# A change to a kernel

A Trainium2 kernel in raw Bass. Each change is traced through the code before it is run; then its result is given, and at the end why.

## The inputs

From the reference program:

~~~python
D_MODEL = 1024
BATCH = 1
SEQ = 1024
DEPTH = 2
DEC_BATCH = 8
DEC_SEQ = 1
PAST_LEN = 8192
PAGE_SIZE = 128
D_MIX = D_MODEL
S5_WIDTH = D_MIX // 4
S5_GROUP = 16
S5_GROUPS = S5_WIDTH // S5_GROUP
S5_STATE = 64
S5_DT_MIN = 1e-3
S5_DT_MAX = 1e-1
MLA_HEADS = 8
MLA_NOPE = 64
MLA_ROPE = 32
MLA_V = 64
MLA_WIDTH = MLA_HEADS * MLA_V
MLA_Q_LORA = D_MODEL // 4
MLA_KV_LORA = D_MODEL // 8
MLA_SCALE = (MLA_NOPE + MLA_ROPE) ** -0.5
ROPE_THETA = 10000.0
GLA_HEADS = 4
GLA_WIDTH = D_MIX - S5_WIDTH - MLA_WIDTH
GLA_DV = GLA_WIDTH // GLA_HEADS
GLA_DK = GLA_DV // 2
GLA_GATE_RANK = 16
GLA_GATE_NORM = 16.0
GLA_CHUNK = 64
D_FF = 11 * D_MODEL // 4
CONV_W = 3
QBLOCK = 128
RMS_EPS = 1e-6
NEG_INF = -1e30
IN_SPLITS = (S5_WIDTH, MLA_Q_LORA, MLA_KV_LORA, MLA_ROPE, GLA_HEADS * GLA_DK, GLA_HEADS * GLA_DK, GLA_WIDTH, GLA_GATE_RANK, GLA_WIDTH)
D_IN = sum(IN_SPLITS)
kernel_name = 'hymba_style_s5_mla_gla_convglu_step'
~~~

The reference program's inputs, by name, type and shape:

~~~text
x_prompt: float32 [1, 1024, 1024]
x_sample: float32 [8, 1, 1024]
cache_mla_ckv: float32 [2, 640, 128, 128]
cache_mla_krope: float32 [2, 640, 128, 32]
page_table: int32 [8, 64]
state_s5: float32 [2, 8, 16, 64, 2]
state_gla: float32 [2, 8, 4, 32, 64]
state_ffn_conv: float32 [2, 8, 2, 2816]
norm_mix_g: float32 [2, 1024]
w_in: float32 [2, 1024, 1456]
s5_a_re: float32 [2, 16, 64]
s5_a_im: float32 [2, 16, 64]
s5_log_dt: float32 [2, 16]
s5_b_re: float32 [2, 16, 64, 16]
s5_b_im: float32 [2, 16, 64, 16]
s5_c_re: float32 [2, 16, 16, 64]
s5_c_im: float32 [2, 16, 16, 64]
s5_d: float32 [2, 256]
s5_w_glu: float32 [2, 256, 256]
s5_b_glu: float32 [2, 256]
mla_q_norm_g: float32 [2, 256]
mla_w_qb: float32 [2, 256, 768]
mla_kv_norm_g: float32 [2, 128]
mla_w_uk: float32 [2, 128, 8, 64]
mla_w_uv: float32 [2, 128, 8, 64]
gla_w_gate: float32 [2, 16, 128]
gla_b_gate: float32 [2, 128]
gla_norm_g: float32 [2, 256]
w_out: float32 [2, 1024, 1024]
norm_ffn_g: float32 [2, 1024]
w_ffn_in: float32 [2, 1024, 5632]
ffn_conv_w: float32 [2, 3, 2816]
ffn_conv_b: float32 [2, 2816]
w_ffn_out: float32 [2, 2816, 1024]
norm_final_g: float32 [1024]
~~~

## The kernel

This version passes the check below. Parts that the changes do not touch are left out, as marked.

~~~python
import math
import concourse.bass as bass
from concourse import mybir
F32 = mybir.dt.float32
F32R = mybir.dt.float32r
I32 = mybir.dt.int32
U32 = mybir.dt.uint32
ALU = mybir.AluOpType
ACT = mybir.ActivationFunctionType
AX = mybir.AxisListType.X
P = 128
D_MODEL = 1024
SEQ = 1024
# ... lines 14 to 17 left out
TOKENS = SEQ + SAMPLES
# ... lines 19 to 25 left out
HEADS, NOPE, ROPE, V_DIM, LATENT, Q_LORA = 8, 64, 32, 64, 128, 256
MLA_SCALE = (NOPE + ROPE) ** -0.5
# ... lines 28 to 30 left out
FT = D_FF // P
EPS = 1e-6
NEG = -1e30
QT = SEQ // P
# ... lines 35 to 53 left out
    def __init__(self, eng, sem, base=0):
        self.eng, self.sem, self.base, self.n = eng, sem, base, 0
# ... lines 56 to 62 left out
class Trunk:
    def __init__(self, nc, I, O, scratch):
        self.nc, self.I, self.O, self.scratch = nc, I, O, scratch
# ... lines 66 to 72 left out
        at = lambda name, shape, word, dt=F32R: nc.alloc_sbuf_tensor_at(name, shape, dt, offset=base + 4 * word)
        two = lambda name, shape, words: [at(f"{name}{i}", shape, w) for i, w in enumerate(words)]
# ... lines 75 to 104 left out
    def sem(self, name):
        s = self.nc.alloc_semaphore(name)
        self.sems.append(s)
        return s
# ... lines 109 to 124 left out
        last = None
# ... lines 126 to 133 left out
        last = None
# ... lines 135 to 146 left out
    def setup(self):
        nc, I, ps, xT, hc, big, vec, cst, idx_f = self.nc, self.I, self.ps, self.xT, self.hc, self.big, self.vec, self.cst, self.idx_f
# ... lines 149 to 165 left out
        with nc.Block() as block:
# ... lines 167 to 199 left out
            def _(act):
                def squares(half, k):
                    cols = slice(512 * half, 512 if half == 0 else TOKENS)
# ... lines 203 to 222 left out
            def _(dve):
# ... lines 224 to 226 left out
                def indices():
# ... lines 228 to 231 left out
                    s.link(dve.tensor_tensor(picked, picked, self.C("page_of").unsqueeze(1).to_broadcast([P, pages // PAGES_GATHER, PAGES_GATHER]), ALU.mult))
# ... lines 233 to 239 left out
                def add(half, k):
                    cols = slice(512 * half, 512 if half == 0 else TOKENS)
# ... lines 242 to 254 left out
    def project(self):
        nc, ps, xT, hc, rstd, wring, s5par = self.nc, self.ps, self.xT, self.hc, self.rstd, self.wring, self.s5par
        L, T, V, C = self.of_layer, self.T, self.V, self.C
# ... lines 258 to 276 left out
        tiles = [(9, [(C_CQ, P, 0)]), (10, [(C_CQ + P, P, 0)]), (11, [(C_CKV, P, 0)]),
                 (12, [(C_KPE, ROPE, q * ROPE) for q in range(4)]),
# ... lines 279 to 309 left out
        b256 = lambda a: a.unsqueeze(2).to_broadcast([P, S5_GROUPS, S5_CH])
        sg, nsg = C("sign"), C("nsign")
        with nc.Block() as block:
            @block.gpsimd
            def _(pool):
                rows = L("s5_a_re").rearrange("g p -> p g"), L("s5_a_im").rearrange("g p -> p g")
                par_in = {"LR": rows[0], "LI": rows[1]}
# ... lines 317 to 558 left out
    def s5_gla(self):
# ... lines 560 to 650 left out
        at = [0]
# ... lines 652 to 655 left out
        S = [take(256) for _ in range(RING)]
# ... lines 657 to 668 left out
        with nc.Block() as block:
            @block.sync
            def _(sp):
# ... lines 672 to 689 left out
                for m in range(2):
                    rows = sy[m * P:(m + 1) * P]
                    sp.dma_start(yT[:, m, 0:SEQ].rearrange("p (t k) -> p t k", t=S5_STEP), rows[:, :, SAMPLES:YW]).then_inc(b_yt, 16)
                    sp.dma_start(yT[:, m, SEQ:TOKENS], rows[:, 0, 0:SAMPLES]).then_inc(b_yt, 16)
# ... lines 694 to 719 left out
            def _(pe):
# ... lines 721 to 803 left out
                def first(n):
                    if n >= 1:
                        pe.wait_ge(c_attm, n)
                    for h in range(GLA_HEADS):
                        rows = slice(32 * h, 32 * h + 32)
                        pe.matmul(ps[:, 2 + h, 0:P], ke[rows, n * P:(n + 1) * P], qe[rows, n * P:(n + 1) * P],
# ... lines 810 to 952 left out
            def _(dve):
# ... lines 954 to 959 left out
                for j in range(S5_LEVELS):
# ... lines 961 to 963 left out
                    re, im = (par(f"{part}{S5_LOG + j}").unsqueeze(2).to_broadcast([P, 16, n]) for part in "CS")
# ... lines 965 to 975 left out
                s.link(dve.tensor_copy(d3, par("rho").unsqueeze(2).to_broadcast([P, 16, S5_CHUNKS])))
# ... lines 977 to 1000 left out
                b8 = lambda x: x.unsqueeze(2).to_broadcast([P, 16, SAMPLES])
# ... lines 1002 to 1024 left out
                b64 = lambda t: t.unsqueeze(2).to_broadcast([P, 8, 64])
# ... lines 1026 to 1028 left out
                        gs.link(TS(qs[:, 0:64:9], T(2)[:, SEQ:TOKENS], SC, None, ALU.mult))
                        dve.wait_ge(c_in, 16)
                        gs.link(TT(s0, s0, b64(E[:, SEQ:TOKENS]), ALU.mult))
                    elif part == 1:
                        dve.wait_ge(c_vb, 64)
                        gs.link(TT(vb, vb, b64(T(3)[:, SEQ:TOKENS]), ALU.mult))
                    else:
                        TT(s0, s0, vb, ALU.add).then_inc(c_sn, 1)
                def residual(m):
                    dve.wait_ge(b_yt, 64)
                    STT(yT[:, m, 0:SEQ].rearrange("p (t k) -> p t k", t=S5_STEP),
                        T(m)[:, 0:SEQ].rearrange("p (k t) -> p t k", t=S5_STEP), V(V_D + m),
                        yT[:, m, 0:SEQ].rearrange("p (t k) -> p t k", t=S5_STEP), ALU.mult, ALU.add).then_inc(b_du, 1)
                    STT(yT[:, m, SEQ:TOKENS], T(m)[:, SEQ:TOKENS], V(V_D + m), yT[:, m, SEQ:TOKENS], ALU.mult, ALU.add).then_inc(b_du, 1)
                def gated(m):
                    dve.wait_ge(b_sg, m + 1)
                    TT(hc[:, m, 0:SEQ].rearrange("p (k t) -> p t k", t=S5_STEP), yT[:, m, 0:SEQ].rearrange("p (t k) -> p t k", t=S5_STEP),
                       sgm[:, m, 0:SEQ].rearrange("p (t k) -> p t k", t=S5_STEP), ALU.mult)
                    TT(hc[:, m, SEQ:TOKENS], yT[:, m, SEQ:TOKENS], sgm[:, m, SEQ:TOKENS], ALU.mult)
                def front(n):
                    dve.wait_ge(c_att, 4 * n + 4)
                    if n >= 2:
                        dve.wait_ge(c_o, n - 1)
                    TT(attm[n % 2], ps[:, 2:6, 0:P], gmask.unsqueeze(1).to_broadcast([P, 4, P]),
                       ALU.mult).then_inc(c_attm, 1)
                    dve.wait_ge(c_prod, n + 1)
                    for z in range(2):
                        c = 2 * n + z
                        end = c * GLA_CHUNK + GLA_CHUNK - 1
                        STT(S[(c + 1) % RING], S[c % RING], E[:, end:end + 1], ps[:, z, 256 * (n % 2):256 * (n % 2) + 256],
                            ALU.mult, ALU.add).then_inc(c_st, 1)
                        dve.wait_ge(c_st, c + 2)
                def variance(n):
                    w = P if n < NB else SAMPLES
                    sn = st[0:w, 4 * (n % 2):4 * (n % 2) + 4]
                    if n >= 2:
                        dve.wait_ge(c_on, n - 1)
                    dve.wait_ge(c_oc, n + 1)
                    gs.link(dve.tensor_reduce(sn, sq[0:w].rearrange("p (h v) -> p h v", h=4), AX, ALU.add))
                    TS(sn, sn, EPS, None, ALU.add).then_inc(c_var, 1)
                def normalize(n):
                    w = P if n < NB else SAMPLES
                    o4 = osb[n % 2][0:w].rearrange("p (h v) -> p h v", h=4)
                    sn = st[0:w, 4 * (n % 2):4 * (n % 2) + 4]
                    dve.wait_ge(c_sd, n + 1)
                    gs.link(dve.reciprocal(sn, sn))
                    TT(o4, o4, sn.unsqueeze(2).to_broadcast([w, 4, 64]), ALU.mult).then_inc(c_on, 1)
                def finish(n):
                    dve.wait_ge(c_ot, n + 1)
                    dve.wait_ge(c_silu, 2)
                    w = P if n < NB else SAMPLES
                    for m in range(2):
                        last = STT(hc[:, 6 + m, n * P:n * P + w], ps[:, 6 + n % 2, 256 + m * P:256 + m * P + w], V(V_GN + m), T(6 + m)[:, n * P:n * P + w],
                                   ALU.mult, ALU.mult)
                    last.then_inc(c_fin, 1)
                front(0)
                for n in range(NB):
                    if n + 1 < NB:
                        front(n + 1)
                    if n >= 1:
                        finish(n - 1)
                    variance(n)
                    normalize(n)
                    if n in (1, 2):
                        residual(n - 1)
                    if 3 <= n <= 5:
                        sample(n - 3)
                finish(NB - 1)
                gated(0)
                variance(NB)
                normalize(NB)
                gated(1)
                finish(NB)
    def mla_prompt(self):
        nc, ps, hc, rstd, big = self.nc, self.ps, self.hc, self.rstd, self.big
        L, T, V, C, W = self.of_layer, self.T, self.V, self.C, self.W
        ident, ones, swap, causal = C("ident", P), C("ones"), C("rope_swap"), C("causal")
        d_tab = self.sem("d_tab")
        d_sq = self.sem("d_sq")
        d_ss = self.sem("d_ss")
# ... lines 1109 to 1114 stand in the diff
        d_tre = self.sem("d_tre")
        d_kp = self.sem("d_kp")
        d_out = self.sem("d_out")
        e_w = [self.sem(f"e_w{i}") for i in range(2)]
        e_wv = self.sem("e_wv")
        e_ax = self.sem("e_ax")
        e_xa = self.sem("e_xa")
        e_xd = self.sem("e_xd")
        e_vm = self.sem("e_vm")
        e_va = self.sem("e_va")
        e_vd = self.sem("e_vd")
        e_s = self.sem("e_s")
        e_nb = self.sem("e_nb")
        e_p = self.sem("e_p")
        e_r = self.sem("e_r")
        e_t = self.sem("e_t")
        e_te = self.sem("e_te")
        e_ta = self.sem("e_ta")
        e_rt = self.sem("e_rt")
        e_o = self.sem("e_o")
        e_oe = self.sem("e_oe")
        e_dve = self.sem("e_dve")
        e_idx = self.sem("e_idx")
        self.first_k, self.first_r = nc.alloc_semaphore("first_k"), nc.alloc_semaphore("first_r")
        self.first_keys = [big[:, i * KEYS_ROW * LATENT:(i + 1) * KEYS_ROW * LATENT] for i in range(4)]
        self.first_rope = T(14, 2)[:, 0:4 * ROPE_ROW * ROPE].rearrange("p (b x) -> p b x", b=4)
        self.ckv_rows = self.I["cache_mla_ckv"].rearrange("l n (q s) c -> (l n q) (s c)", s=KEYS_ROW)
        self.rope_rows = self.I["cache_mla_krope"].rearrange("l n (q s) c -> (l n q) (s c)", s=ROPE_ROW)
        at = [1344]
        def take(n):
            at[0] += n
            return W(at[0] - n, n)
        wqn, wqr, wuk = ([take(n) for _ in range(2)] for n in (256, 256, P))
        wqn, wqr = ([w.rearrange("p (k c) -> p k c", k=2) for w in ws] for ws in (wqn, wqr))
        wuv = take(HEADS * V_DIM)
        cosq, sinq = take(TOKENS)[0:64], take(TOKENS)[0:64]
        small_pT = [take(512) for _ in range(2)]
        rden = [take(2 * P) for _ in range(2)]
        rT = take(2 * P)
        wukT = W(0, 256).rearrange("p (z c) -> p z c", z=2)
        st = W(256, 24)
        self.qs = qs = W(1024, 64).rearrange("p (b h) -> p b h", b=8)
        self.qr = qr = W(1088, 64).rearrange("p (b h) -> p b h", b=8)
        self.ckv_s, self.kpe_s, self.ct_s = W(1184, 8), self.wring[0:ROPE, 1192:1200], self.wring[0:8, 1200:1328]
        vt = big[:, 5 * TOKENS:5 * TOKENS + QT * 512].rearrange("p (t c) -> p t c", t=QT)
        ct = big[:, 16 * TOKENS:16 * TOKENS + 9 * P].rearrange("p (t c) -> p t c", t=9)
        kt = T(18)[:, 0:9 * ROPE].rearrange("p (t c) -> p t c", t=9)
        r2 = T(19)
        keys = [[T(0), T(1)], [T(12), T(13)]]
        query = [[T(14), T(15)], [T(20), T(21)]]
        prob, pT = [T(16), T(17)], [small_pT, [T(18), T(19)]]
        KQ = NOPE + ROPE
        PAIRS = HEADS // 2
        NV = 2 * QT
        order = [(z, q) for j in range(4) for z in range(2) for q in (QT - 1 - j, j)]
        units = [(p, z, q) for p in range(PAIRS) for z, q in order]
        NU = len(units)
        banks_of = [q // 4 + 1 for _, _, q in units]
        first_bank = [sum(banks_of[:i]) for i in range(NU + 1)]
        copied_by = ["DA"[g] if u % 2 == 0 else "A" for u in range(NU) for g in range(banks_of[u])]
        STEPS = "DAAADDDAAD"
        NS = len(STEPS)
        step_at = {v: j for j, v in enumerate((0, 1, 2, 4, 5, 6, 8, 9, 10, 12))}
        VALUES_BANK = 7
        kinds = STEPS
        step_of, values_of = {(0, j): j for j in range(NS)}, []
        for u in range(NU):
            p, v = u // NV, u % NV
            if v in step_at and p + 1 < PAIRS:
                step_of[p + 1, step_at[v]] = len(kinds)
                kinds += STEPS[step_at[v]]
            if v % 4 == 3:
                values_of.append(len(kinds))
                kinds += "V"
        def drained(eng, k):
            eng.wait_ge({"A": e_xa, "D": e_xd, "V": e_oe}[kinds[k]], kinds[:k + 1].count(kinds[k]))
        def copied(eng, at):
            eng.wait_ge({"A": e_ta, "D": e_te}[copied_by[at]], copied_by[:at + 1].count(copied_by[at]))
        def score_banks(u):
            return ps[:, 2 * (u // 2 % 2):2 * (u // 2 % 2) + 2, :].rearrange("p b n -> p (b n)") if u % 2 == 0 else ps[:, 4, :]
        def bound(u):
            return st[:, u % 4:u % 4 + 1]
        def total(u):
            return st[:, 4 + u % 8:5 + u % 8]
        inverse = st[:, 12:16]
        chunk = lambda c: slice(c * NCOL, (c + 1) * NCOL)
        kchunk = lambda c: slice(c * 512, (c + 1) * 512)
        w_qb = L("mla_w_qb").rearrange("(k p) (h e) -> p k h e", p=P, h=HEADS)
        w_uk = L("mla_w_uk").rearrange("l h n -> l (h n)")
        W_LOADS = 16 * 9
        with nc.Block() as block:
            @block.sync
            def _(sp):
                for i in range(2):
                    sp.dma_start(T(2 + i), self.I["rope"][i]).then_inc(d_tab, 16)
                def weights(p):
                    w = p % 2
                    if p >= 2:
                        sp.wait_ge(e_ax, NS * (p - 1))
                    for k in range(2):
                        pair = w_qb[:, k, 2 * p:2 * p + 2, :]
                        heads = lambda t: t.rearrange("p (h e) -> p h e", h=2)
                        sp.dma_start(heads(wqn[w][:, k, :]), pair[:, :, 0:NOPE]).then_inc(e_w[w], 16)
                        sp.dma_start(heads(wqr[w][:, k, 0:64]), pair[:, :, NOPE:KQ]).then_inc(e_w[w], 16)
                        swapped = heads(wqr[w][:, k, 64:128])
                        sp.dma_start(swapped[:, :, 0:16], pair[:, :, NOPE + 16:KQ]).then_inc(e_w[w], 16)
                        sp.dma_start(swapped[:, :, 16:32], pair[:, :, NOPE:NOPE + 16]).then_inc(e_w[w], 16)
                    sp.dma_start(wuk[w], w_uk[:, p * P:(p + 1) * P]).then_inc(e_w[w], 16)
                weights(0)
                sp.dma_start(wuv, L("mla_w_uv").rearrange("l h n -> l (h n)")).then_inc(e_wv, 16)
                weights(1)
                sp.wait_ge(d_tre, 5)
                sp.dma_start(L("new_ckv_prompt").rearrange("b g p c -> p (b g) c"), ct[:, 0:QT, :]).then_inc(d_out, 16)
                sp.dma_start(L("new_ckv_sample").rearrange("b s c -> (b s) c"), ct[0:SAMPLES, QT, :]).then_inc(d_out, 16)
                sp.dma_start(L("new_krope_prompt").rearrange("b g p c -> p (b g) c"), kt[:, 0:QT, :]).then_inc(d_out, 16)
                sp.dma_start(L("new_krope_sample").rearrange("b s c -> (b s) c"), kt[0:SAMPLES, QT, :]).then_inc(d_out, 16)
                weights(2)
                weights(3)
                sp.wait_ge(d_out, 64)
            @block.gpsimd
            def _(pool):
                pool.wait_ge(d_n, 2)
                for pair in keys:
                    for k in pair:
                        pool.tensor_copy(k[NOPE:KQ, 0:SEQ], T(4)[NOPE:KQ, 0:SEQ]).then_inc(d_kp, 1)
# ... lines 1240 to 1245 stand in the diff
                    pool.indirect_dma_start(self.first_rope[:, i, :], None, self.rope_rows, at).then_inc(self.first_r, 16)
                for i in range(4):
                    at = bass.IndirectOffsetOnAxis(self.idx_i[:, LAPS, i:i + 1].bitcast(U32), 0)
                    pool.indirect_dma_start(self.first_keys[i], None, self.ckv_rows, at).then_inc(self.first_k, 16)
            @block.tensor
            def _(pe):
                pe.wait_ge(d_sq, 1)
                self.product(pe, 3, [(ones, T(15))]).then_inc(d_ss, 1)
                pe.wait_ge(d_sq, 3)
                self.product(pe, 0, [(ones, T(13)), (ones, T(14))]).then_inc(d_ss, 1)
                pe.wait_ge(d_var, 2)
                self.product(pe, 0, [(swap, T(12))]).then_inc(d_sw, 1)
                pe.wait_ge(d_n, 1)
                for q in range(2):
                    for j in range(4):
                        t = 4 * q + j
                        last = pe.transpose(ps[:, 3 + q, j * P:(j + 1) * P], T(11)[:, t * P:(t + 1) * P], ident)
                    last.then_inc(d_tr, 1)
                pe.transpose(ps[0:8, 5, 0:P], T(11)[:, SEQ:TOKENS], ident).then_inc(d_tr, 1)
                pe.wait_ge(d_n, 2)
                for t in range(QT):
                    last = pe.transpose(ps[:, 6, t * ROPE:(t + 1) * ROPE], T(4)[0:ROPE, t * P:(t + 1) * P], ident[0:ROPE, 0:ROPE])
                last.then_inc(d_tr, 1)
                pe.transpose(ps[0:8, 7, 0:ROPE], T(4)[0:ROPE, SEQ:TOKENS], ident[0:ROPE, 0:ROPE]).then_inc(d_tr, 1)
                def step(p, j):
                    k, w = step_of[p, j], p % 2
                    if p == 0:
                        bank = 2 + k % 6
                        if k >= 6:
                            drained(pe, k - 6)
                    else:
                        bank = 7
                        drained(pe, k - 1)
                    if j == 0:
                        pe.wait_ge(e_w[w], W_LOADS * (p // 2 + 1))
                        last = pe.transpose(ps[:, bank, 0:P], wuk[w], ident)
                    elif j in (1, 2, 3):
                        for kk in range(2):
                            last = pe.matmul(ps[:, bank, 0:NCOL], wqn[w][:, kk, :], T(9 + kk)[:, chunk(j - 1)], start=(kk == 0), stop=(kk == 1))
                    elif j in (4, 5, 6):
                        for kk in range(2):
                            last = pe.matmul(ps[:, bank, 0:NCOL], wqr[w][:, kk, :], T(9 + kk)[:, chunk(j - 4)], start=(kk == 0), stop=(kk == 1))
                    elif j in (7, 8):
                        x = T(11)[:, kchunk(j - 7)]
                        last = pe.matmul(ps[:, bank, 0:x.shape[1]], wuk[w], x, start=True, stop=True)
                    else:
                        drained(pe, step_of[p, 0])
                        drained(pe, step_of[p, 3])
                        for z in range(2):
                            last = pe.matmul(ps[:, bank, z * SAMPLES:(z + 1) * SAMPLES], wukT[0:64, z, :], query[w][z][0:NOPE, SEQ:TOKENS],
                                             start=True, stop=True)
                    last.then_inc(e_ax, 1)
# ... lines 1298 to 1304 stand in the diff
                        pe.wait_ge(e_p, u - 3)
                    if u % 2 == 1 and u >= 2:
                        pe.wait_ge(e_p, u - 1)
                    n = (q + 1) * P
                    for c in range(0, n, 512):
                        w = min(512, n - c)
                        last = pe.matmul(score_banks(u)[:, c:c + w], query[p % 2][z][0:KQ, q * P:(q + 1) * P],
                                         keys[p % 2][z][0:KQ, c:c + w], start=True, stop=True)
                    last.then_inc(e_s, 1)
                def transposes(u):
                    p, z, q = units[u]
                    pe.wait_ge(e_p, u + 1)
                    for g in range(banks_of[u]):
                        at = first_bank[u] + g
                        if at >= 2:
                            copied(pe, at - 2)
                        for kb in range(4 * g, min(4 * g + 4, q + 1)):
                            last = pe.transpose(ps[:, 5 + at % 2, (kb % 4) * P:(kb % 4 + 1) * P], prob[u % 2][:, kb * P:(kb + 1) * P], ident)
                        last.then_inc(e_t, 1)
                def values(i):
                    p, j = i // 4, i % 4
                    drained(pe, values_of[i] - 1)
                    pe.wait_ge(e_r, i + 1)
                    for w in range(2):
                        pe.transpose(ps[:, VALUES_BANK, (2 * w + 1) * P:(2 * w + 2) * P], rden[i % 2][:, w * P:(w + 1) * P], ident)
                    for at in (first_bank[4 * i + 4] - 1, first_bank[4 * i + 2], first_bank[4 * i + 3] - 1):
                        copied(pe, at)
                    for w, q in ((1, QT - 1 - j), (0, j)):
                        for kb in range(q + 1):
                            for z in range(2):
                                h = 2 * p + z
                                last = pe.matmul(ps[64 * z:64 * z + 64, VALUES_BANK, 2 * w * P:(2 * w + 1) * P], vt[:, kb, h * V_DIM:(h + 1) * V_DIM],
                                                 pT[w][z][:, kb * P:(kb + 1) * P], start=(kb == 0), stop=(kb == q))
                    last.then_inc(e_o, 1)
                pe.wait_ge(d_tre, 5)
                pe.wait_ge(d_n, 4)
                for j in range(NS):
                    step(0, j)
                drained(pe, 2)
                for u in range(3):
                    scores(u)
                drained(pe, 9)
                pe.wait_ge(e_wv, 16)
                for t in range(QT):
                    if t >= 2:
                        pe.wait_ge((e_va, e_vd)[t % 2], t // 2)
                    pe.matmul(ps[:, 5 + t % 2, :], T(11)[:, t * P:(t + 1) * P], wuv, start=True, stop=True).then_inc(e_vm, 1)
                pe.wait_ge(e_va, QT // 2)
                pe.wait_ge(e_vd, QT // 2)
                for u in range(NU):
                    p, v = u // NV, u % NV
                    transposes(u)
                    if u + 3 < NU:
                        scores(u + 3)
                    if v in step_at and p + 1 < PAIRS:
                        step(p + 1, step_at[v])
                    if v % 4 == 3:
                        values(u // 4)
            @block.scalar
            def _(act):
                for dst, src in ((15, 11), (13, 9), (14, 10)):
                    act.activation(T(dst), T(src), ACT.Square).then_inc(d_sq, 1)
                for i, (r, bank, width) in enumerate(((r2, 3, LATENT), (rstd[:, :], 0, Q_LORA))):
                    act.wait_ge(d_ss, i + 1)
                    act.activation(n3(r), self.psn(bank), ACT.Ln, scale=1.0 / width, bias=self.small[:, 20:21]).then_inc(d_var, 1)
                for i, r in enumerate((r2, rstd[:, :])):
                    act.wait_ge(d_var, i + 1)
                    act.activation(r, r, ACT.Exp, scale=-0.5, bias=self.small[:, 21:22] if i else 0.0).then_inc(d_rs, 1)
                for q in range(2):
                    act.wait_ge(d_tr, q + 1)
                    act.activation(ct[:, 4 * q:4 * q + 4, :].rearrange("p t c -> p (t c)"), ps[:, 3 + q, :], ACT.Copy).then_inc(d_tre, 1)
                act.wait_ge(d_tr, 3)
                act.activation(ct[0:8, QT, :], ps[0:8, 5, 0:P], ACT.Copy).then_inc(d_tre, 1)
                act.activation(self.ct_s, ps[0:8, 5, 0:P], ACT.Copy)
                act.wait_ge(d_tr, 4)
                act.activation(kt[:, 0:QT, :].rearrange("p t c -> p (t c)"), ps[:, 6, 0:QT * ROPE], ACT.Copy).then_inc(d_tre, 1)
                act.wait_ge(d_tr, 5)
                act.activation(kt[0:8, QT, :], ps[0:8, 7, 0:ROPE], ACT.Copy).then_inc(d_tre, 1)
                act.activation(self.ckv_s, T(11)[:, SEQ:TOKENS], ACT.Copy)
                act.activation(self.kpe_s, T(4)[0:ROPE, SEQ:TOKENS], ACT.Copy)
                def drain(p, j):
                    k, w = step_of[p, j], p % 2
                    bank = 2 + k % 6 if p == 0 else VALUES_BANK
                    act.wait_ge(e_ax, NS * p + j + 1)
                    for z in range(2):
                        to = query[w][z][0:NOPE, chunk(j - 1)] if j < 4 else keys[w][z][0:NOPE, kchunk(j - 7)]
                        last = act.activation(to, ps[64 * z:64 * z + 64, bank, 0:to.shape[1]], ACT.Copy)
                    last.then_inc(e_xa, 1)
                def exponentials(u):
                    p, z, q = units[u]
                    act.wait_ge(e_nb, u + 1)
                    if u >= 2:
                        act.wait_ge(e_t, first_bank[u - 1])
                    if u >= 8:
                        act.wait_ge(e_r, u // 4 - 1)
                    n = (q + 1) * P
                    act.activation(prob[u % 2][:, 0:n], score_banks(u)[:, 0:n], ACT.Exp, bias=bound(u),
                                   accum_out=total(u)).then_inc(e_p, 1)
                def copies(u):
                    p, z, q = units[u]
                    if u // 4:
                        act.wait_ge(e_o, u // 4)
                    for g in range(banks_of[u]):
                        at = first_bank[u] + g
                        w = (min(4 * g + 4, q + 1) - 4 * g) * P
                        if copied_by[at] == "A":
                            act.wait_ge(e_t, at + 1)
                            act.activation(pT[1 - u % 2][z][:, 4 * g * P:4 * g * P + w], ps[:, 5 + at % 2, 0:w], ACT.Copy).then_inc(e_ta, 1)
                def factors(i):
                    act.wait_ge(e_o, i + 1)
                    if i:
                        act.wait_ge(e_oe, i)
                    act.activation(rT.rearrange("p (w c) -> p w c", w=2),
                                   ps[:, VALUES_BANK, :].rearrange("p (w x c) -> p w x c", w=2, x=2)[:, :, 1, :], ACT.Copy).then_inc(e_rt, 1)
                for j in (1, 2, 3, 7, 8):
                    drain(0, j)
                act.wait_ge(d_out, 64)
                exponentials(0)
                for t in range(0, QT, 2):
                    act.wait_ge(e_vm, t + 1)
                    act.activation(vt[:, t, :], ps[:, 5, :], ACT.Copy).then_inc(e_va, 1)
                    if t == 0:
                        exponentials(1)
                for u in range(NU):
                    p, v = u // NV, u % NV
                    if u and u % 4 == 0:
                        factors(u // 4 - 1)
                    copies(u)
                    if u + 2 < NU:
                        exponentials(u + 2)
                    if v in step_at and p + 1 < PAIRS and STEPS[step_at[v]] == "A":
                        drain(p + 1, step_at[v])
                factors(NU // 4 - 1)
            @block.vector
            def _(dve):
                TT, TS, STT = dve.tensor_tensor, dve.tensor_scalar, dve.scalar_tensor_tensor
                s = Steps(dve, e_dve)
                dve.wait_ge(d_tab, 32)
                s.link(TT(T(4), T(12), T(2), ALU.mult))
                dve.wait_ge(d_rs, 1)
                STT(T(11), T(11), V(V_KVN), r2, ALU.mult, ALU.mult).then_inc(d_n, 1)
                dve.wait_ge(d_sw, 1)
                s.link(TT(n3(T(12)), self.psn(0), n3(T(3)), ALU.mult))
                TT(T(4), T(4), T(12), ALU.add).then_inc(d_n, 1)
                dve.wait_ge(d_rs, 2)
                for m in range(2):
                    STT(T(9 + m), T(9 + m), V(V_QN + m), rstd[:, :], ALU.mult, ALU.mult).then_inc(d_n, 1)
                def drain(p, j):
                    k, w = step_of[p, j], p % 2
                    bank = 2 + k % 6 if p == 0 else VALUES_BANK
                    dve.wait_ge(e_ax, NS * p + j + 1)
                    if j == 0:
                        dve.tensor_copy(wukT[0:64, 0, :], ps[0:64, bank, 0:P])
# ... lines 1458 to 1463 stand in the diff
                        if j == 6 and p == 0:
                            for z in range(2):
                                rotated(0, z)
                            rotated_samples(0)
                    else:
                        for z in range(2):
                            h = 2 * p + z
                            last = dve.tensor_copy(qs[:, :, h:h + 1], ps[:, bank, z * SAMPLES:(z + 1) * SAMPLES].unsqueeze(2))
                        last.then_inc(e_xd, 1)
                def rotated(p, z):
                    rows = slice(ROPE * z, ROPE * z + ROPE)
                    TT(query[p % 2][z][NOPE:KQ, :], cosq[rows], sinq[rows], ALU.add).then_inc(e_q, 1)
                def rotated_samples(p):
                    dve.wait_ge(e_q, 2 * p + 2)
                    for z in range(2):
                        h = 2 * p + z
                        for i in range(4):
                            dve.tensor_copy(qr[32 * i:32 * i + 32, :, h:h + 1], query[p % 2][z][NOPE:KQ, SEQ:TOKENS].unsqueeze(2))
                def maxima(u):
                    p, z, q = units[u]
                    n = (q + 1) * P
                    dve.wait_ge(e_s, u + 1)
                    two = score_banks(u)
                    s.link(TT(two[:, n - P:n], two[:, n - P:n], causal, ALU.add))
                    if u >= 4:
                        dve.wait_ge(e_p, u - 3)
                    dve.reduce_max(bound(u), two[:, 0:n], AX, negate=True).then_inc(e_nb, 1)
                def reciprocals(i):
                    dve.wait_ge(e_p, 4 * i + 4)
                    s.link(dve.reciprocal(inverse, st[:, 4 + 4 * (i % 2):8 + 4 * (i % 2)]))
                    if i >= 2:
                        dve.wait_ge(e_o, i - 1)
                    for w in range(2):
                        last = dve.tensor_copy(rden[i % 2][:, w * P:(w + 1) * P].rearrange("p (z c) -> p z c", z=2),
                                               inverse[:, 1 - w:4 - w:2].unsqueeze(2).to_broadcast([P, 2, 64]))
                    last.then_inc(e_r, 1)
                def copies(u):
                    at = first_bank[u]
                    dve.wait_ge(e_t, at + 1)
                    if u // 4:
                        dve.wait_ge(e_o, u // 4)
                    dve.tensor_copy(pT[1][units[u][1]][:, 0:512], ps[:, 5 + at % 2, :]).then_inc(e_te, 1)
                def output(i):
                    p, j = i // 4, i % 4
                    dve.wait_ge(e_rt, i + 1)
                    blocks = hc[:, 2 + p, 0:SEQ].rearrange("p (a c) -> p a c", c=P)
                    TT(blocks[:, j:QT - j:QT - 1 - 2 * j, :], ps[:, VALUES_BANK, :].rearrange("p (w x c) -> p w x c", w=2, x=2)[:, :, 0, :],
                       rT.rearrange("p (w c) -> p w c", w=2), ALU.mult).then_inc(e_oe, 1)
                for j in (0, 4, 5, 6, 9):
                    drain(0, j)
                for u in range(3):
                    maxima(u)
                for t in range(1, QT, 2):
                    dve.wait_ge(e_vm, t + 1)
                    dve.tensor_copy(vt[:, t, :], ps[:, 6, :]).then_inc(e_vd, 1)
                dve.wait_ge(d_out, 64)
                for u in range(NU):
                    p, v = u // NV, u % NV
                    if u % 2 == 0:
                        copies(u)
                    if u and u % 4 == 0:
                        output(u // 4 - 1)
                    if u % 4 == 2:
                        reciprocals(u // 4)
                    if u + 3 < NU:
# ... lines 1529 to 1538 stand in the diff
        L, T, V, C, W = self.of_layer, self.T, self.V, self.C, self.W
        ident = C("ident", P)
        f_zero = self.sem("f_zero")
        f_wuv = self.sem("f_wuv")
        f_self = self.sem("f_self")
        f_sd = self.sem("f_sd")
        f_k = [[self.first_k, self.sem("f_k0_1")], [self.sem(f"f_k1_{z}") for z in range(2)]]
        f_r = [self.first_r, self.sem("f_r1")]
        self.sems += [self.first_k, self.first_r]
        self.first_w = nc.alloc_semaphore("first_w")
        w_out = L("w_out").rearrange("(k p) n -> p k n", p=P)
        f_rl = self.sem("f_rl")
        f_t = self.sem("f_t")
        f_ea = self.sem("f_ea")
        f_ed = self.sem("f_ed")
        f_s = self.sem("f_s")
        f_mx = self.sem("f_mx")
        f_nb = self.sem("f_nb")
        f_p = self.sem("f_p")
        f_v = self.sem("f_v")
        f_oc = self.sem("f_oc")
        f_end = self.sem("f_end")
        f_dve = self.sem("f_dve")
        at = {"big": 0, "wring": 1344}
        def take(n, where="wring"):
            a = at[where]
            at[where] = a + n
            assert at[where] <= {"big": FT * TOKENS, "wring": 3 * D_FF}[where]
            return (big if where == "big" else self.wring)[:, a:a + n]
        KB = [self.first_keys + [None] * 4, [None] * SAMPLES]
        at["big"] = 4 * KEYS_ROW * LATENT
        for slot, i in [(0, i) for i in range(4, 8)] + [(1, i) for i in range(6)]:
            KB[slot][i] = take(KEYS_ROW * LATENT, "big")
        at["big"] = 16 * TOKENS
        for i in (6, 7):
            KB[1][i] = take(KEYS_ROW * LATENT, "big")
        KSETS = 2
        KT_ = [take(4 * 512, "big") for _ in range(KSETS)]
        RB = [self.first_rope, take(4 * ROPE_ROW * ROPE).rearrange("p (b x) -> p b x", b=4)]
        rord = take(8 * P)
        rtb = take(2 * 512)
        prob = take(8 * P)
        pT = self.rstd[:, 0:8 * P]
        q32 = W(0, SAMPLES * 32)
        qr32 = W(256, SAMPLES * 32)
        acc = [W(512, P), W(640, P)]
        selT = W(768, 256)[0:64]
        oT = take(64)
        px = take(8)[0:64]
        pxT = take(64)[0:8]
        own = take(256)[0:8]
        st = take(32)
        wuv = self.s5par[:, :, :].rearrange("p a b -> p (a b)")[:, 0:HEADS * V_DIM]
        m = [[st[:, 2 * z + i:2 * z + i + 1] for i in range(2)] for z in range(2)]
        nb = [st[:, 4 + i:5 + i] for i in range(2)]
        alpha = [st[:, 6 + i:7 + i] for i in range(2)]
        rs = [st[:, 8 + i:9 + i] for i in range(2)]
        mx = [st[:, 10 + i:11 + i] for i in range(2)]
        lsum = [st[:, 12 + z:13 + z] for z in range(2)]
        mine_max = st[0:64, 14:15]
        GR = 2 * GATHERS
        S_BANK, V_BANK, RING = 3, (5, 6), ((0, 1), (2, 7))
        ckv_rows, krope_rows = self.ckv_rows, self.rope_rows
        turns, order = [], {}
        def turn(kind, x, k):
            order[kind, x, k] = len(turns)
            turns.append((kind, x, k))
        for k in range(2):
            turn("lat", 0, k)
        turn("rot", 0, 0)
        for k in range(2):
            turn("lat", 1, k)
        for g in range(GR):
            if g + 1 < GR:
                for k in range(2):
                    turn("lat", 2 * g + 2, k)
                turn("lat", 2 * g + 3, 0)
                turn("rot", g + 1, 0)
                turn("lat", 2 * g + 3, 1)
            turn("prob", g, 0)
# ... lines 1619 to 1626 left out
        with nc.Block() as block:
# ... lines 1628 to 1657 left out
            def _(pe):
# ... lines 1659 to 1676 left out
                def rotated_scores(g):
# ... lines 1678 to 1681 left out
                    for c in range(2):
                        for i in range(4):
                            b, at = 4 * z + i, row_tile(c, i) * ROPE
                            pe.matmul(ps[32 * i:32 * i + 32, S_BANK + c, :], qr32[at:at + ROPE, 32 * b:32 * b + 32],
                                      rtb[at:at + ROPE, c * 512:(c + 1) * 512], start=True, stop=False)
# ... lines 1687 to 1710 left out
                pe.matmul(x, W(1088, 64)[0:ROPE], self.kpe_s, start=False, stop=True).then_inc(f_self, 1)
# ... lines 1712 to 1759 left out
            def _(act):
# ... lines 1761 to 1764 left out
                def reorder(g):
# ... lines 1766 to 1769 left out
                    keys = RB[z][:, :, (n % 2) * KEYS_ROW * ROPE:(n % 2 + 1) * KEYS_ROW * ROPE].rearrange("p b (t c) -> p t b c", c=ROPE)
                    turned = rord.rearrange("p (t b c) -> p t b c", b=4, c=ROPE)
# ... lines 1772 to 1801 left out
            def _(dve):
# ... lines 1803 to 1811 left out
                dve.tensor_copy(qr32.rearrange("p (b x) -> p b x", x=32)[:, :, 0:8], self.qr)
# ... lines 1813 to 1874 left out
                for z in range(2):
                    rows = slice(64 * z, 64 * z + 64)
                    dve.tensor_copy(hc[rows, 2:6, SEQ:TOKENS], v[rows, :, z, :])
    def out_raw(self, m):
        at = (2, 3, 4, 5, 0, 1, 6, 7)[m] * D_MODEL
        return self.stream_raw[:, :, :].rearrange("p k n -> p (k n)")[:, at:at + D_MODEL]
    def out_and_ffn(self):
# ... lines 1882 to 1942 left out
        PAIRS = FT // 2
        def last_pair(i):
            return isinstance(i, int) and i == PAIRS - 1
# ... lines 1946 to 1949 left out
        def pipeline(eng, up, down):
            up(0, 0)
            with eng.Fori(0, (PAIRS - 3) // 2) as j:
# ... lines 1953 to 1955 left out
            for i in range(PAIRS - 2, PAIRS):
                up(i, i % 2)
                down(i - 1, (i - 1) % 2)
            down(PAIRS - 1, (PAIRS - 1) % 2)
        with nc.Block() as block:
            @block.sync
            def _(sp):
# ... lines 1963 to 1975 left out
                def down_weights(f):
                    sp.wait_ge(g_ds, f + 1)
                    sp.dma_start(raw_down.unsqueeze(1), w_down[:, bass.ds(f, 1), :]).then_inc(g_wo, 16)
# ... lines 1979 to 1997 left out
            def _(pe):
# ... lines 1999 to 2042 left out
                def down(i, parity):
# ... lines 2044 to 2048 left out
                    for n in range(KT):
# ... lines 2050 to 2054 left out
                        cols = slice(n * P, (n + 1) * P)
                        self.split_product(pe, 3 * ((n + 1) % 2), [(dH[t][:, cols], dL[t][:, cols], aH[:, t, :], aL[:, t, :])
                                                                   for t in range(2)]).then_inc(g_mm, 1)
                def down_and_tails(i, parity):
                    down(i, parity)
                    if isinstance(i, int) and i == PAIRS - 2:
# ... lines 2061 to 2149 left out
            def _(dve):
# ... lines 2151 to 2191 left out
                def up(i, parity):
                    for t in range(2):
# ... lines 2194 to 2196 left out
                        dve.tensor_copy(cp[:, t, :].unsqueeze(1), cpar[:, bass.ds(f, 1), :])
# ... lines 2198 to 2201 left out
                        dve.tensor_copy(self.gtail[:, bass.ds(f, 1), :], g[t][:, SEQ:TOKENS + 2].unsqueeze(1))
                        st.link(TS(c, g[t][:, 2:], w[2], w[3], ALU.mult, ALU.add))
                        st.link(STT(c[:, 0:SEQ], g[t][:, 1:SEQ + 1], w[1], c[:, 0:SEQ], ALU.mult, ALU.add))
                        cs = c[:, SEQ:TOKENS].unsqueeze(1)
# ... lines 2206 to 2231 left out
                def down(i, parity):
                    for n in range(KT):
                        dve.wait_ge(g_mm, 8 * i + (n + 1))
                        TT(n3(xT[:, n, :]), n3(xT[:, n, :]), self.psn(3 * ((n + 1) % 2)), ALU.add).then_inc(g_ev, 1)
                        if isinstance(i, int) and i == PAIRS - 2 and n == 3:
                            down_split(PAIRS - 1, 1)
# ... lines 2238 to 2327 left out
OUTPUTS = {
    "y_prompt": (1, SEQ, D_MODEL), "y_sample": (SAMPLES, 1, D_MODEL),
    "new_ckv_prompt": (DEPTH, 1, QT, PAGE, LATENT), "new_krope_prompt": (DEPTH, 1, QT, PAGE, ROPE),
    "new_s5_prompt": (DEPTH, 1, S5_GROUPS, S5_STATE, 2), "new_gla_prompt": (DEPTH, 1, GLA_HEADS, GLA_DK, GLA_DV),
    "new_conv_prompt": (DEPTH, 1, 2, D_FF), "new_ckv_sample": (DEPTH, SAMPLES, 1, LATENT),
    "new_krope_sample": (DEPTH, SAMPLES, 1, ROPE), "new_s5_sample": (DEPTH, SAMPLES, S5_GROUPS, S5_STATE, 2),
# ... lines 2334 to 2345 left out
def shape_constants():
# ... lines 2347 to 2362 left out
    half = ROPE // 2
# ... lines 2364 to 2366 left out
    sgn = np.where(r % ROPE < half, -1.0, 1.0)[:, None]
# ... lines 2368 to 2376 left out
    I = {n: nc.dram_tensor(f"in_{n}", a.shape, mybir.dt.from_np(a.dtype), kind="ExternalInput").ap() for n, a in arrays.items()}
# ... lines 2378 to 2385 left out
~~~

## The check

Each version is built for the chip and then run in the instruction-level simulator with its race detector on. The run must end, and the outputs must be finite and agree with the reference within bounds. A version can fail by a data race, a semaphore race, a deadlock, NaN or inf, wrong values, a read of memory that it has not written, or a refusal by the build. The simulator fills memory that was never written with NaN and refuses most reads of bytes that still belong to an earlier tile.

## Change 1, to the kernel above

~~~diff
--- before.py
+++ after.py
@@ -1109,6 +1109,8 @@
         d_var = self.sem("d_var")
         d_rs = self.sem("d_rs")
         e_q = self.sem("e_q")
+        e_qp = self.sem("e_qp")
+        e_qs = self.sem("e_qs")
         d_sw = self.sem("d_sw")
         d_n = self.sem("d_n")
         d_tr = self.sem("d_tr")
@@ -1240,6 +1242,22 @@
                 pool.wait_ge(d_kp, 4)
                 pool.tensor_copy(self.idx_i[:, :, :], self.idx_f[:, :, :]).then_inc(e_idx, 1)
                 pool.wait_ge(e_idx, 1)
+                for p in range(1, PAIRS):
+                    drained(pool, step_of[p, 6])
+                    if p == 2:
+                        pool.wait_ge(e_s, NV)
+                    if p == 3:
+                        pool.wait_ge(e_qs, 1)
+                        pool.wait_ge(e_s, 2 * NV)
+                    for z in range(2):
+                        rows = slice(ROPE * z, ROPE * z + ROPE)
+                        pool.tensor_tensor(query[p % 2][z][NOPE:KQ, :], cosq[rows], sinq[rows], ALU.add).then_inc(e_qp, 1)
+                    pool.wait_ge(e_qp, 2 * p)
+                    for z in range(2):
+                        for i in range(4):
+                            last = pool.tensor_copy(qr[32 * i:32 * i + 32, :, 2 * p + z:2 * p + z + 1],
+                                                    query[p % 2][z][NOPE:KQ, SEQ:TOKENS].unsqueeze(2))
+                    last.then_inc(e_qs, 1)
                 pool.wait_ge(e_s, (PAIRS - 1) * NV)
                 for i in range(4):
                     at = bass.IndirectOffsetOnAxis(self.idx_i[:, 0, i:i + 1].bitcast(U32), 0)
@@ -1298,7 +1316,7 @@
                 def scores(u):
                     p, z, q = units[u]
                     if u % NV == 0:
-                        pe.wait_ge(e_q, 2 * p + 2)
+                        pe.wait_ge(e_q if p == 0 else e_qp, 2 * p if p else 2)
                         drained(pe, step_of[p, 8])
                         pe.wait_ge(d_kp, 4)
                     if u % 2 == 0 and u >= 4:
@@ -1458,6 +1476,8 @@
                         dve.tensor_copy(wukT[0:64, 1, :], ps[64:128, bank, 0:P]).then_inc(e_xd, 1)
                     elif j < 7:
                         cols = chunk(j - 4)
+                        if j == 4 and p >= 2:
+                            dve.wait_ge(e_qp, 2 * p - 2)
                         TT(cosq[:, cols], ps[0:64, bank, 0:NCOL], T(2)[0:64, cols], ALU.mult)
                         last = s.link(TT(sinq[:, cols], ps[64:128, bank, 0:NCOL], T(3)[64:128, cols], ALU.mult))
                         dve.sem_inc(e_xd, 1)
@@ -1529,10 +1549,6 @@
                         maxima(u + 3)
                     if v in step_at and p + 1 < PAIRS and STEPS[step_at[v]] == "D":
                         drain(p + 1, step_at[v])
-                    if v in (9, 10) and p + 1 < PAIRS:
-                        rotated(p + 1, v - 9)
-                    if v == 11 and p + 1 < PAIRS:
-                        rotated_samples(p + 1)
                 output(NU // 4 - 1)
     def mla_sample(self):
         nc, ps, hc, big = self.nc, self.ps, self.hc, self.big
~~~

### Trace

1. The hunks in order.
 - `e_qp` and `e_qs` are allocated.
 - Pool gains a loop p = 1..3. It writes `query[p % 2][z][NOPE:KQ, :]` from `cosq`, `sinq`, then copies sample columns into `qr`, with waits on `e_xd`, `e_s`, `e_qp`, `e_qs`.
 - PE `scores` waits on `e_q` for p = 0 and on `e_qp` at 2p otherwise.
 - DVE `drain` with j == 4, p >= 2 waits for `e_qp` at 2p-2.
 - The DVE calls `rotated(p + 1, v - 9)` and `rotated_samples(p + 1)` go away; those for p = 0 stay.

2. Operand legality. `pool.tensor_tensor(query[p % 2][z][NOPE:KQ, :], cosq[rows], sinq[rows], ALU.add)` has SBUF operands only: `cosq`, `sinq` are `take(TOKENS)[0:64]` of `wring`, and query is T(14), T(15), T(20), T(21). The Trainium skill bars GpSimd from PSUM, and no PSUM is touched. Inputs start at partition 0 or 32 and the output at 64, width 32. The `qr` copies go from 64 to 0, 32, 64, 96. The skill says core k owns 16 partitions for ordinary compute, but does not say that an output must start where its input does. Nothing printed refuses the shift, so it remains a small risk. Shapes agree: [32, 1032] for the add, [32, 8, 1] on both sides of the copy. The names `drained`, `step_of`, `query`, `qr` and `cosq` are bound before the block, and `last` is set in the loop.

3. Are `cosq` and `sinq` complete when Pool reads them? `drained(pool, step_of[p, 6])` waits for `e_xd` at the count of "D" through that step. Per pair STEPS = "DAAADDDAAD" has D at j = 0, 4, 5, 6, 9. For p = 0 that is 5; for p = 1, j = 6 is the ninth D, so 9; p = 2 gives 14 and p = 3 gives 19. DVE issues drains in that same order and increments once per drain. In j = 4..6, `last = s.link(TT(sinq...` precedes `dve.sem_inc(e_xd, 1)`. The body of `link` is left out; other uses place dependent reads straight after it, so it reads as an increment with a wait. The cosq instruction goes ahead of the sinq one on a strict FIFO engine, so count 9 covers all three column chunks of both tables.

4. Can DVE overwrite the tables while Pool still reads? For p = 2, j = 4 happens at u = 21 (v = 5) and waits for `e_qp` >= 2, which is Pool's two additions for p = 1. For p = 3, at u = 37, it waits for 4, both additions of p = 2. For p = 1 there is no wait, yet the only earlier readers are `rotated(0, z)` on DVE itself, with `rotated_samples(0)` waiting for `e_q` >= 2 before any p = 1 drain. This closes.

5. Does Pool overwrite query rows still in use? p = 1 writes T(20), T(21), and no printed access in this block uses rows 64 to 95 of those before. p = 2 writes T(14), T(15) again; readers are the scores of units 0..15 and DVE's `rotated_samples(0)`. `pool.wait_ge(e_s, NV)` with NV = 16 covers the scores. The DVE copies come before the p = 2, j = 6 drain in DVE order, whose count 14 Pool awaits. p = 3 writes query[1]: units 16..31 need `e_s` >= 32, which is `2 * NV`, and Pool's own sample copies for p = 1 are covered by `pool.wait_ge(e_qs, 1)`. PE's j = 9 product and ACT's drains touch rows 0..63 only.

6. Pool after Pool. The Trainium skill's GPSIMD page warns that consecutive Pool instructions are no barrier between cores. The copies into `qr` read what the additions wrote, and `pool.wait_ge(e_qp, 2 * p)` stands between: 2, 4, 6 against two increments per pair. The eight copies per pair write disjoint places, head columns 2p+z in four partition blocks.

7. Is the PE read protected? `scores(16)` is issued at u = 13 and waits for `e_qp` >= 2; `scores(32)` waits for 4; `scores(48)` waits for 6. Each needs Pool's two additions for that pair. For p = 0 the wait is `e_q` >= 2, as DVE still produces it. The counts match and each semaphore has one incrementing engine.

8. Does a cycle of waits form? Pool p = 1 needs j = 6 drained at u = 8; PE requires it at u = 13. Pool p = 2 needs `e_s` >= 16, reached when PE issues scores(15) at u = 12, and the drain at u = 24, while PE asks at u = 29. Pool p = 3 needs `e_s` >= 32, issued at u = 28, and the drain at u = 40; PE asks at u = 45. DVE at u = 21 needs only Pool p = 1, at u = 37 only p = 2. Pool's earlier waits, `d_n` 2, `d_kp` 4 and `e_idx` 1, are met from the p = 0 preparation. No cycle appears.

9. The gathers that follow. `self.first_rope` lies on T(14, 2), and the DMA overwrites query[0]. `pool.wait_ge(e_s, (PAIRS - 1) * NV)` = 48 covers the scores of p = 2. New here: Pool's own p = 2 sample copies read T(14)[64:96, SEQ:TOKENS], and their `e_qs` value 2 is never awaited. Could the DMA land before they read? Pool awaits `e_qp` >= 6 in the p = 3 pass; those additions follow the p = 2 copies. An instruction completes when all eight cores are done, and each core finishes its share of N before N+1, so `e_qp` = 6 implies the p = 2 copies are done. The p = 3 copies read T(20), T(21), away from T(14..15) and from `first_keys` at the start of `big`. Ordered.

10. `qr` now has Pool as a writer, and mla_sample reads it on DVE and PE. That is a later Block; ACT's `self.kpe_s` write, also without a semaphore, crosses the same boundary to PE. DVE's columns 0 and 1 are written before the `e_xd` counts that Pool awaits. The clearing lines of the two extra semaphores are left out.

11. Weighing. The query rewrite removed from DVE stood behind DVE's own `e_s` waits in `maxima`, which ordered it after the scores, and the new Pool waits replace that order. The riskiest new access is Pool's sample read of T(14) before the gather, closed by `pool.wait_ge(e_qp, 2 * p)` at p = 3. Left over are the partition shift on GpSimd and unseen semaphore bookkeeping. The forecast is a pass.

Verdict before the run: it passes the check (chance of passing: 83 in 100).

### Result

The version failed with a data race.

~~~text
RaceCondition: Serialization hazard (Pool instruction with Q7 core 0 reading SBUF partitions 64-79 then Pool instruction with Q7 core 4 reading SBUF partitions 64-79): the earlier instruction is Pool instruction #73 and engine Pool is only synchronized with Pool instructions through #65 when the current instruction issues; two Q7 cores both reading, or both writing, the same 16 SBUF partitions at the same time can corrupt data and hang the Pool engine (seen on trn2 hardware). Make the Pool engine wait for the earlier instruction's completion before it issues the current one.
Earlier instruction:
I-3344 :  PL TensorCopy out=[dt.float32@wring_set+812103:[[8448, 32], [8, 8]]] in=[dt.float32@big_set+1475752:[[22704, 32], [1, 8]]]  update:S[e_qs]++1
Current instruction:
I-3348 :  PL DMACopy out=[dt.float32@big_set+14448:[[22704, 128], [1, 512]]] in=[dt.float32@in_cache_mla_krope_set:[[512, 10240], [1, 512]], dt.uint32@idx_i_set:[[96, 128], [1, 1]], R[Pool_last_index_3346]] queue=qPoolDynamic mode=Copy oob_is_err=True cce_op=AluOpType.bypass single_packet=False ant_dge_precooked=False  update:S[first_r]+=16
~~~

## Trying a fix

The message sets two reads of partitions 64-79 against each other. #73, I-3344, is the last p = 3 copy: it carries `e_qs` and reads `query[p % 2][z][NOPE:KQ, SEQ:TOKENS]`. Its cores count from partition 64, so core 0 reads 64-79. I-3348, the first gather into `self.first_rope`, takes `idx_i` indices from 128 partitions, so core 4 reads 64-79. Pool's last wait on its own work is `pool.wait_ge(e_qp, 2 * p)` at 6, which ends at the second addition, #65. The eight added copies, #66-#73, follow it; `pool.wait_ge(e_s, (PAIRS - 1) * NV)` observes PE only. Step 9 ordered the bytes, not the cores. A repair can await the third `e_qs` increment before the first gather. The earlier printed switches between core layouts already wait, on `d_kp` and `e_idx`.

~~~diff
--- before.py
+++ after.py
@@ -1259,4 +1259,5 @@
                                                     query[p % 2][z][NOPE:KQ, SEQ:TOKENS].unsqueeze(2))
                     last.then_inc(e_qs, 1)
+                pool.wait_ge(e_qs, PAIRS - 1)
                 pool.wait_ge(e_s, (PAIRS - 1) * NV)
                 for i in range(4):
~~~

`e_qs` rises once per pair on the last copy, so 3 is reachable and covers #66-#73. Inside the loop every access starts at a multiple of 32, so cores 0 and 1 keep the same halves of each block and need no further wait. Nothing that produces `e_qs` depends on the gathers, so no cycle forms. The remaining risk is a fault in later code that the early stop hid, likely at the handover of `qr` to the next block; a pass is favoured. Chance of passing: 88 in 100.

The patched version passed the check.

The run confirms that awaiting the third `e_qs` increment before the first gather clears the hazard, and the check finds no further fault; the patched version was not run on a chip. It cures the fault with one wait and keeps the whole change. It gives up only the chance for the first gather to issue while the last copies still run.

## Why change 1 failed

The deciding rule comes from the message: two Q7 cores must not both read, or both write, the same 16 SBUF partitions at once, even where the bytes differ. The hazard is real on trn2: it can corrupt data and hang the engine.

Before the change the additions and sample copies for p = 1..3 ran on DVE. The last Pool compute instruction before the gathers was the `idx_i` copy, and `pool.wait_ge(e_idx, 1)` awaited it.

The trace in hindsight. Step 9 went wrong. It saw that an `e_qs` value "is never awaited", then asked only whether the gather's destination overwrites query rows. For p = 3 it closed with "The p = 3 copies read T(20), T(21), away from T(14..15)". That tests byte overlap, and leaves out the gather's own index read and the possibility that two cores serve one partition group.

Step 6 cited the warning about consecutive Pool instructions but applied it only to stale data between additions and copies. Step 2 noted the input at partition 64 and asked only about legality.

The code showed it: the copy starts at `NOPE`, `self.idx_i[:, 0, i:i + 1]` spans all partitions, and the only `e_qs` wait before it asks for 1, which the p = 1 copies already give. Even the existing `pool.wait_ge(d_kp, 4)` separates copies starting at partition 64 from the full-width `idx_i` copy. Step 11 therefore named the wrong riskiest access. The recounted semaphore values in steps 3, 4, 5, 7 and 8 hold.

To carry over. When compute moves to Pool with operands starting away from partition 0, compare which Q7 core reads or writes each 16 partitions in Pool instructions with no wait between them, a following gather's index read included. Where two cores both read, or both write, the same 16 partitions, check that Pool awaits the earlier instruction's completion, even if the bytes are disjoint. A wait on a later instruction of the same run can serve, as the one increment on #73 covers #66-#73 here.
